# A change to a kernel

A Trainium2 kernel in raw Bass. Each change is traced through the code before it is run; then its result is given, and at the end why.

## The inputs

From the reference program:

~~~python
D_MODEL = 1024
BATCH = 1
SEQ = 256
DEPTH = 2
HEAD_DIM = 64
ROPE_THETA = 10000.0
NORM_EPS = 1e-6
MOBA_HEADS = 8
MOBA_BLOCK = 256
MOBA_TOPK = 3
MOBA_Q_CHUNK = 128
MOBA_WIDTH = MOBA_HEADS * HEAD_DIM
RET_HEADS = 4
RET_QK_DIM = 64
RET_V_DIM = 128
RET_CHUNK = 128
RET_THETA = 10000.0
RET_QK_WIDTH = RET_HEADS * RET_QK_DIM
RET_V_WIDTH = RET_HEADS * RET_V_DIM
EVEN_IN_WIDTH = 3 * MOBA_WIDTH + 2 * RET_QK_WIDTH + 2 * RET_V_WIDTH
EVEN_MIX_WIDTH = MOBA_WIDTH + RET_V_WIDTH
DIL_HEADS = D_MODEL // HEAD_DIM
DIL_PATTERNS = ((128, 1), (512, 4), (2048, 16))
DIL_BLOCK = 128
ODD_IN_WIDTH = 3 * DIL_HEADS * HEAD_DIM
ODD_MIX_WIDTH = DIL_HEADS * HEAD_DIM
MOE_GROUPS = 4
MOE_EXPERTS_PER_GROUP = 8
MOE_EXPERTS = MOE_GROUPS * MOE_EXPERTS_PER_GROUP
MOE_TOPK = 2
MOE_HIDDEN = D_MODEL // 2
MOE_ROW_BLOCK = 128
kernel_name = 'hybrid_moba_retnet_dilated_hmoe'
_drawn_inputs = setup_inputs
def setup_inputs(seed: int = 0) -> dict:
    key = jax.random.key(seed)
    ks = jax.random.split(key, 17)
    n_even = (DEPTH + 1) // 2
    n_odd = DEPTH // 2
    def dense(k, shape, fan_in):
        return jax.random.normal(k, shape, jnp.float32) * (fan_in ** -0.5)
    def gain(k, shape):
        return 1.0 + 0.02 * jax.random.normal(k, shape, jnp.float32)
    return {
        'x': jax.random.normal(ks[0], (BATCH, SEQ, D_MODEL), jnp.float32),
        'mix_norm_even': gain(ks[1], (n_even, D_MODEL)),
        'w_in_even': dense(ks[2], (n_even, D_MODEL, EVEN_IN_WIDTH), D_MODEL),
        'w_out_even': dense(ks[3], (n_even, EVEN_MIX_WIDTH, D_MODEL), EVEN_MIX_WIDTH),
        'mix_norm_odd': gain(ks[4], (n_odd, D_MODEL)),
        'w_in_odd': dense(ks[5], (n_odd, D_MODEL, ODD_IN_WIDTH), D_MODEL),
        'w_out_odd': dense(ks[6], (n_odd, ODD_MIX_WIDTH, D_MODEL), ODD_MIX_WIDTH),
        'ffn_norm': gain(ks[7], (DEPTH, D_MODEL)),
        'w_router_group': dense(ks[8], (DEPTH, D_MODEL, MOE_GROUPS), D_MODEL),
        'b_router_group': 0.01 * jax.random.normal(ks[9], (DEPTH, MOE_GROUPS), jnp.float32),
        'w_router_expert': dense(ks[10], (DEPTH, D_MODEL, MOE_EXPERTS), D_MODEL),
        'b_router_expert': 0.01 * jax.random.normal(ks[11], (DEPTH, MOE_EXPERTS), jnp.float32),
        'w_expert_gate': dense(ks[12], (DEPTH, MOE_EXPERTS, D_MODEL, MOE_HIDDEN), D_MODEL),
        'w_expert_up': dense(ks[13], (DEPTH, MOE_EXPERTS, D_MODEL, MOE_HIDDEN), D_MODEL),
        'w_expert_down': dense(ks[14], (DEPTH, MOE_EXPERTS, MOE_HIDDEN, D_MODEL), MOE_HIDDEN),
        'final_norm': gain(ks[15], (D_MODEL,)),
    }
def setup_inputs(seed=0):
    import zlib
    import numpy as np
    out = dict(_drawn_inputs(seed))
    spreads = {}
    factors = {'mix_norm_odd': 2.889,
     'b_router_group': 3.303,
     'b_router_expert': 3.07,
     'final_norm': 2.862}
    for name, (base, spread) in spreads.items():
        noise = np.random.default_rng([zlib.crc32(name.encode()), seed]).standard_normal(out[name].shape)
        drawn = base * np.exp(spread * noise) if base else spread * noise
        out[name] = jnp.asarray(drawn.astype(out[name].dtype))
    for name, factor in factors.items():
        out[name] = (out[name] * factor).astype(out[name].dtype)
    return out
~~~

## The kernel

This version passes the check below. Parts that the changes do not touch are left out, as marked.

~~~python
from contextlib import ExitStack
import numpy as np
import concourse.bass as bass
from concourse import mybir
F32 = mybir.dt.float32
F32R = mybir.dt.float32r
I32 = mybir.dt.int32
U32 = mybir.dt.uint32
ALU = mybir.AluOpType
ACT = mybir.ActivationFunctionType
AX = mybir.AxisListType
P = 128
D = 1024
SEQ = 256
T = SEQ // P
C = D // P
LAYERS = 2
HEAD = 64
# ... lines 19 to 30 left out
MIX_BEGUN, MIX_TAIL, MIX_LATE = 4, 2, 4
MIX_TURNS = ((0, 0), (0, 1), (0, 2), (0, 3), (0, 4), (0, 5), (0, 6), (1, 0), (0, 7), (1, 1), (1, 2), (1, 4),
             (1, 5), (1, 6), (1, 7), (1, 3))
MIX_TURN = {at: i for i, at in enumerate(MIX_TURNS)}
# ... lines 35 to 46 left out
EXPERTS = 32
GROUPS = 4
SLOTS = 32
GE = 4
GROUPS_OF = EXPERTS // GE
AHEAD = 2
HID = 512
UNITS = 12
PAIR_AT = (0, 2, 4, 6)
DOWN_AT = (8, 9, 10, 11)
KT_AT, QT_AT = 6, 7
HEADS_AT = 8
W_OUT_AT = (9, 10)
SPLIT_AT = 10
MIX_AT = 11
QUARTER = D // 4
MAX_ROUNDS = SEQ // SLOTS
COPIES = 3
FIRST_PIECES = (4, 8)
# ... lines 66 to 71 stand in the diff
UNIT = 4096
CONST_WIDTHS = (
    ("ident", P), ("before", P), ("ones", P), ("iota", 33), ("limits", 7), ("slots", SLOTS),
    ("rope_cos", T * HEAD), ("rope_sin", T * HEAD), ("ret_sin", T * HEAD),
    ("ret_cos", T * HEAD), ("mask0", 3 * P),
    ("decay", RET * 2 * P),
    ("mask1", 3 * P),
)
KEPT_CONSTS = 3 * P + 40 + SLOTS + 3 * T * HEAD
HEAD_CONSTS = T * HEAD + 3 * P
CONST_AT = {}
_at = 0
for _name, _w in CONST_WIDTHS:
    CONST_AT[_name] = (_at, _w)
    _at += _w
CONST_COLS = _at
def shape_constants():
# ... lines 89 to 111 left out
    half = HEAD // 2
    pos = np.arange(SEQ, dtype=f)[:, None]
    inv = (f(1.0) / (f(10000.0) ** (np.arange(half, dtype=f) * f(2.0 / HEAD)))).astype(f)
# ... lines 115 to 119 left out
    freq = (f(1.0) / (f(10000.0) ** np.linspace(0.0, 1.0, half, dtype=f))).astype(f)
# ... lines 121 to 131 left out
class Chain:
    def __init__(self, eng, sem, base=0):
        self.eng, self.sem, self.base, self.n = eng, sem, base, 0
    def link(self, ins):
        self.n += 1
        ins.then_inc(self.sem, 1)
        self.eng.wait_ge(self.sem, self.base + self.n)
def group_no(r, g):
    return r * GROUPS_OF + g
def expert_no(r, g, k):
    return r * EXPERTS + g * GE + k
# ... lines 143 to 145 left out
def build(nc, x, mix_even, w_in_even, w_out_even, mix_odd, w_in_odd, w_out_odd, ffn_norm,
# ... lines 147 to 150 left out
    with ExitStack() as ctx:
        def sb(name, shape, dt=F32):
            return ctx.enter_context(nc.sbuf_tensor(name, shape, dt))
        def sem(name):
            return ctx.enter_context(nc.semaphore(name))
        def sems(name, n):
            return [sem(f"{name}{i}") for i in range(n)]
# ... lines 158 to 162 left out
        ring = sb("ring", [P, UNITS, UNIT])
        h = sb("h", [P, T, D])
        xn_at = next_place()
        xn = sb("xn", [P, T * D])
        scratch_at = next_place()
        scratch = sb("scratch", [P, 1792])
        cst = sb("cst", [P, KEPT_CONSTS])
# ... lines 170 to 176 left out
        banks = ctx.enter_context(nc.psum_tensor("banks", [P, 8, 512], F32))
        psum = [banks[:, i, :] for i in range(8)]
        def const(name, *shape):
            at, w = CONST_AT[name]
            if name in ("ret_cos", "mask0"):
                v = ring[:, HEADS_AT, UNIT - HEAD_CONSTS + at - KEPT_CONSTS:UNIT - HEAD_CONSTS + at - KEPT_CONSTS + w]
            elif name == "mask1":
                v = ring[:, HEADS_AT, UNIT - w:UNIT]
            elif name == "decay":
                v = ring[:, MIX_AT, UNIT - w:UNIT]
            else:
                v = cst[:, at:at + w]
# ... lines 189 to 210 left out
        qT = ring[:, QT_AT, 0:2048].rearrange("p (a s) -> p a s", a=8)
        kT = ring[:, KT_AT, 0:2048].rearrange("p (a s) -> p a s", a=8)
        probT = [xn[:, 384 * i:384 * i + 384] for i in range(4)]
        v_sb = ring[:, HEADS_AT, 0:2048].rearrange("p (t d) -> p t d", t=T)
        prob = [ring[:, HEADS_AT if i < 4 else KT_AT, 2048 + 384 * (i % 4):2048 + 384 * (i % 4) + 384]
                for i in range(PROBS)]
        late_prob = [ring[:, QT_AT, 2048 + 384 * i:2048 + 384 * i + 384] for i in range(HEADS[0] - 3)]
        def head_prob(l, m):
            return prob[m % PROBS] if l else (prob[4], prob[5], *late_prob, prob[0])[m]
        rg = ring[:, KT_AT, 3072:4096].rearrange("p (t d) -> p t d", t=T)
        o_ret = ring[:, MIX_AT, 2048:3072].rearrange("p (t d) -> p t d", t=T)
# ... lines 222 to 239 left out
        gain_row = ring[:, 0, 0:D]
        gain_rows = ring[:, 0, D:2 * D]
# ... lines 242 to 252 left out
        rrstd = small[:, 248:256]
        bnst = small[:, 258:306].rearrange("p (a s) -> p a s", a=2 * RET)
        expg = small[:, 136:144].rearrange("p (t e) -> p t e", t=T)
        half_exp = small[:, 144:146]
        cnt = small[:, 146:148]
        newton = small[:, 258:266]
        posm = sb("posm", [P, T, EXPERTS])
        gate = sb("gate", [P, T, EXPERTS])
        asg = sb("asg", [P, T, EXPERTS])
        limhit = small[:, 184:184 + MAX_ROUNDS - 1]
        x_loaded = sems("x_loaded", T)
        w_begun = sems("w_begun", len(BEGUN))
        const_loaded = sems("const_loaded", 4)
        gain_loaded = sem("gain_loaded")
        router_loaded = sem("router_loaded")
# ... lines 268 to 274 stand in the diff
        out_stored = sem("out_stored")
        squared = sem("squared")
        gained = sem("gained")
        out_ready = sems("out_ready", T)
        var_ready = sem("var_ready")
        pow_ready = sem("pow_ready")
        root_steps = sem("root_steps")
        rstd_ready = sem("rstd_ready")
        xn_scaled = sem("xn_scaled")
        h_turned = sem("h_turned")
        hT_ready = sem("hT_ready")
        hT_copied = sem("hT_copied")
        w_rt_ready = sem("w_rt_ready")
        h_high_ready = sem("h_high_ready")
        w_high_ready = sem("w_high_ready")
# ... lines 290 to 293 left out
        proj_done = sems("proj_done", LAYERS)
        bank_out = [sems(f"bank_out{l}_", 4) for l in range(LAYERS)]
        rot_ready = sem("rot_ready")
        rot_turned = sems("rot_turned", LAYERS)
        qkT_ready = sems("qkT_ready", LAYERS)
        s_done = sems("s_done", LAYERS)
        s_out = sems("s_out", LAYERS)
# ... lines 301 to 303 left out
        p_turned = sems("p_turned", LAYERS)
        pT_even = sems("pT_even", LAYERS)
        pT_odd = sems("pT_odd", LAYERS)
        pair_done = sems("pair_done", LAYERS)
        oT_high = sem("oT_high")
        oT_ready = sems("oT_ready", LAYERS)
        retT_high = sem("retT_high")
        mix_high_ready = sem("mix_high_ready")
        mix_low_ready = sem("mix_low_ready")
        mix_part_used = sem("mix_part_used")
        mix_xn_used = sem("mix_xn_used")
        ret_ready = sem("ret_ready")
        ret_done = sem("ret_done")
        ret_var = sem("ret_var")
        ret_pow = sem("ret_pow")
        ret_normed = sem("ret_normed")
        swish_begun = sem("swish_begun")
        swish_turned = sem("swish_turned")
        swished = sem("swished")
        ret_turned = sem("ret_turned")
# ... lines 324 to 330 stand in the diff
        assigned = sem("assigned")
        placed = sem("placed")
        first_gates = sem("first_gates")
        gate_steps = sem("gate_steps")
        rounds_ready = sem("rounds_ready")
# ... lines 336 to 342 stand in the diff
        gatedT_ready = sems("gatedT_ready", LAYERS)
        gathered = sems("gathered", LAYERS)
        xT_ready = sems("xT_ready", LAYERS)
        gate_up_done = sems("gate_up_done", LAYERS)
        gate_up_out = sems("gate_up_out", LAYERS)
        hid_ready = sems("hid_ready", LAYERS)
        hidT_ready = sems("hidT_ready", LAYERS)
        down_done = sems("down_done", LAYERS)
        y_ready = sems("y_ready", LAYERS)
        sums_begun = sem("sums_begun")
        scattered = sems("scattered", LAYERS)
        h_even_back = sem("h_even_back")
        h_odd_back = sem("h_odd_back")
        dve_moe = sems("dve_moe", LAYERS)
        n_ret = [RET, 0]
# ... lines 358 to 366 left out
        place_bank = [psum[b][:, 0:EXPERTS] for b in (6, 3)]
        block = ctx.enter_context(nc.Block())
        @block.sync
        def _(sp):
            gate_rows = w_gate.rearrange("l e (p c) n -> (l e) p (c n)", c=C)
            up_rows = w_up.rearrange("l e (p c) n -> (l e) p (c n)", c=C)
            down_rows = w_down.rearrange("l e (p j) n -> (l e) p (j n)", p=P)
            def load_pair(l, row, k):
                unit = PAIR_AT[k]
                sp.dma_start(ring[:, unit, :], gate_rows[row]).then_inc(pair_arrived[l][k], 16)
                sp.dma_start(ring[:, unit + 1, :], up_rows[row]).then_inc(pair_arrived[l][k], 16)
            def load_down(l, row, b):
                sp.dma_start(ring[:, DOWN_AT[b], :], down_rows[row]).then_inc(down_arrived[l][b], 16)
            def load_first(l):
                for k in range(GE - 1):
                    for n, rows in enumerate((gate_rows, up_rows)):
# ... lines 383 to 385 left out
                        sp.dma_start(ring[:, PAIR_AT[k] + n, :], rows[l * EXPERTS + k]).then_inc(pair_arrived[l][k], 16)
                row, early = l * EXPERTS + GE - 1, slice(UNIT // 2, UNIT)
                if l:
                    sp.dma_start(ring[:, QT_AT, early], up_rows[row][:, early]).then_inc(pair_arrived[l][GE - 1], 16)
# ... lines 390 to 392 left out
                late = slice(0, UNIT // 2 if l else UNIT)
                sp.dma_start(ring[:, KT_AT, :], gate_rows[row]).then_inc(pair_arrived[l][GE - 1], 16)
                sp.dma_start(ring[:, QT_AT, late], up_rows[row][:, late]).then_inc(pair_arrived[l][GE - 1], 16)
                sp.wait_ge(pair_done[l], HEADS[l] // 2)
                load_down(l, l * EXPERTS, 0)
                sp.wait_ge(mixed, 2 * T * l + T)
                load_down(l, l * EXPERTS + 1, 1)
                inner, outer = slice(1, 3), slice(0, 4, 3)
                for signal, count, quarters in ((mix_rest_used, l + 1, (slice(2, 4), inner)),
                                                (mixed, 2 * T * l + T * 2, (slice(0, 2), outer))):
                    sp.wait_ge(signal, count)
                    for k, q in zip(range(2, GE), quarters):
                        sp.dma_start(ring[:, DOWN_AT[k], :].rearrange("p (a n) -> p a n", a=4)[:, q, :],
                                     down_rows[l * EXPERTS + k].rearrange("p (a n) -> p a n", a=4)[:, q, :])\
                          .then_inc(down_arrived[l][k], 16)
            def next_pair(l, free, expert, k):
                sp.wait_ge(gate_up_done[l], free + 1)
                load_pair(l, l * EXPERTS + expert, k)
# ... lines 411 to 422 stand in the diff
                    next_pair(l, e + AHEAD, at + (GE + AHEAD), (k + AHEAD) % GE)
                with sp.Fori(0, GROUPS_OF - 2) as g:
                    for k in range(GE):
                        step(r * EXPERTS + GE * g + k, GE * g + k, k)
                for e in range(EXPERTS - 8, EXPERTS - 6):
                    step(r * EXPERTS + e, e, e % GE)
            def load_across(l, r):
                for k in range(6):
                    e = r * EXPERTS + k - 6
                    next_down(l, e, EXPERTS - AHEAD + k if k < AHEAD else k - AHEAD, (k + AHEAD) % GE)
                    next_pair(l, e + AHEAD, k, k % GE)
            def load_w_out(l, n):
                sp.dma_start(ring[:, W_OUT_AT[n], :].rearrange("p (c n) -> p c n", c=C),
                             w_out[l][0].rearrange("(c p) n -> p c n", p=P)[:, :, 512 * n:512 * n + 512])\
                  .then_inc(w_arrived[6 + n], 16)
# ... lines 438 to 446 left out
            more = None
            for l in range(LAYERS):
                w_in_v = w_in[l][0].rearrange("(c p) n -> p c n" if l else "(p c) n -> p c n", c=C)
                for j in range(NW):
                    if l:
                        sp.wait_ge(gate_up_done[l - 1], expert_no(more, GROUPS_OF - 1, j // 2) + 1)
                    b = BLOCKS[l][j]
                    block, source = ring[:, j, :].rearrange("p (c n) -> p c n", c=C), w_in_v[:, :, 512 * b:512 * b + 512]
                    if j == 0:
                        for i, begun in enumerate(w_begun):
                            part = slice(*BEGUN[i])
# ... lines 458 to 461 left out
                        if l == 0:
                            sp.dma_start(cst[:, P:], consts[:, P:KEPT_CONSTS]).then_inc(const_loaded[1], 16)
# ... lines 464 to 467 left out
                    if l == 0 and j == 2:
                        for name, first in (("ret_cos", KEPT_CONSTS), ("mask0", KEPT_CONSTS + T * HEAD),
                                            ("decay", KEPT_CONSTS + HEAD_CONSTS)):
                            sp.dma_start(const(name), consts[:, first:first + CONST_AT[name][1]])\
# ... lines 472 to 482 left out
                if l:
                    first = CONST_AT["mask1"][0]
                    sp.wait_ge(down_done[l - 1], expert_no(more, GROUPS_OF - 1, 0) + 1)
                    sp.dma_start(const("mask1"), consts[:, first:first + 3 * P]).then_inc(const_loaded[3], 16)
                    sp.wait_ge(down_done[l - 1], expert_no(more, GROUPS_OF - 1, 1) + 1)
                load_w_out(l, 0)
                load_first(l)
                row = l * EXPERTS + GE
                for i, end in enumerate(FIRST_PIECES):
                    if end < C:
                        sp.wait_ge(piece_used, (len(FIRST_PIECES) - 1) * l + i + 1)
                    else:
                        sp.wait_ge(gate_up_done[l], 1)
                    cols = slice(512 * (FIRST_PIECES[i - 1] if i else 0), 512 * end)
                    for n, rows in enumerate((gate_rows, up_rows)):
                        sp.dma_start(ring[:, PAIR_AT[0] + n, cols], rows[row][:, cols]).then_inc(pair_arrived[l][0], 16)
                next_pair(l, 1, 1 + GE, 1)
                sp.wait_ge(rounds_ready, l + 1)
                more = sp.value_load(rounds_i[0:1, l:l + 1], min_val=0, max_val=MAX_ROUNDS - 1)
                with sp.If(more > 0):
                    with sp.Fori(0, more) as r:
# ... lines 504 to 511 stand in the diff
            sp.wait_ge(out_stored, T * 16)
        @block.gpsimd
        def _(pool):
            pool.memset(half_exp, -0.5).then_inc(pow_ready, 1)
            pool.wait_ge(pow_ready, 1)
            def rsqrt_norm(ph):
                for t in range(T):
                    one = slice(t, t + 1)
                    pool.wait_ge(var_ready, T * ph + t + 1)
                    pool.tensor_tensor(rstd[:, one], var[:, one], half_exp[:, 0:1], ALU.pow).then_inc(pow_ready, 1)
                    if ph % 2:
                        steps = ROOT_STEPS * (T * (ph // 2) + t)
                        pool.wait_ge(pow_ready, T * ph + t + 2)
                        pool.tensor_tensor(newt[:, one], rstd[:, one], rstd[:, one], ALU.mult).then_inc(root_steps, 1)
# ... lines 526 to 531 left out
            def gates(l):
# ... lines 533 to 543 left out
                step(pool.tensor_tensor(chosen, chosen, weight.unsqueeze(3).broadcast_to([P, T, 2, EXPERTS]),
                                        ALU.mult))
                step(pool.tensor_tensor(gate[:, :, 0:EXPERTS], chosen[:, :, 0, :], chosen[:, :, 1, :], ALU.add))
# ... lines 547 to 570 left out
        def _(act):
            def square(ph, t, half):
                if ph % 2:
                    unused = mix_bank(1, t)[:, :] if half else psum[4 + t][:, :]
                else:
                    unused = xn_t[:, t, 512 * half:512 * half + 512]
                act.activation(unused, h[:, t, 512 * half:512 * half + 512],
                               ACT.Square, scale=D ** -0.5, accum_out=sq[:, t, half:half + 1]).then_inc(squared, 1)
            def copy_qkT(l, s):
# ... lines 580 to 582 left out
                cols = slice(P * t, P * t + P)
# ... lines 584 to 587 left out
                if q_pairs:
                    a, n = q_pairs
                    last = act.copy(qT[:, a:a + n, cols], src[:, 0:n, :])
                if k_pairs:
                    a, n = k_pairs
                    last = act.copy(kT[:, a:a + n, cols], src[:, 4 - n:4, :])
                last.then_inc(qkT_ready[l], 1)
            def exponentials(l, m):
                act.wait_ge(s_out[l], m + 1)
                b = head_prob(l, m)
                for t, cols in ((0, slice(0, P)), (1, slice(P, 3 * P))):
                    last = act.activation(b[:, cols], b[:, cols], ACT.Exp, bias=negm[:, m, t:t + 1], scale=-1.0,
# ... lines 600 to 609 left out
                act.copy(o_high[:, a, :], psum[4 + a % 2][:, 0:SEQ]).then_inc(oT_high, 1)
            def split_mix(l, n, i):
                c = i
                if i == 0:
                    act.wait_ge(w_arrived[6 + n], 16 * (l + 1))
                if (n, i) in MIX_WAITS:
                    act.wait_ge(mix_part_used, l * MIX_PARTS + MIX_WAITS[n, i])
                if n and i == 0:
                    act.wait_ge(pair_done[l], HEADS[l] // 2)
                if (n, i) == (1, 6):
                    act.wait_ge(mixed, 2 * T * l + T)
                act.copy(mix_high(n, i), ring[:, W_OUT_AT[n], 512 * c:512 * c + 512]).then_inc(mix_high_ready, 1)
            def silu_inputs(l, e, first=False):
                act.wait_ge(gate_up_done[l], e + 1)
                if not first:
# ... lines 625 to 632 stand in the diff
            def group(l, r, g, last=False):
                for k in range(GE):
                    e = expert_no(r, g, k)
                    spreading = last and l == LAYERS - 1 and k < T
# ... lines 637 to 643 stand in the diff
                    if not last or k < GE - AHEAD:
                        silu_inputs(l, e + AHEAD)
            def split_hT(l, t, q):
                act.wait_ge(h_turned, 4 * (2 * l) + (2 * q + t if l else 2 * t + q) + 1)
                act.copy(h_high[:, 4 * q:4 * q + 4, P * t:P * t + P],
                         turn_bank(2 * l, t, q)[:, :].rearrange("p (a s) -> p a s", a=4)).then_inc(h_high_ready, 1)
            def split_chunks(l, j, first_c, last_c):
                for c in range(first_c, last_c):
                    u = C * j + c
                    if j == 0 and c < len(w_begun):
                        act.wait_ge(w_begun[c], 16 * (l + 1))
                    elif c in (0, C // 2):
                        act.wait_ge(w_arrived[j], 16 * (l + 1))
                    if u >= PARTS:
                        before_j, before_c = divmod(u - PARTS, C)
# ... lines 659 to 662 left out
                    act.activation(w_high[u % PARTS], ring[:, j, 512 * c:512 * c + 512], ACT.Copy,
# ... lines 664 to 677 left out
            act.dma_start(cst[:, 0:P], consts[:, 0:P]).then_inc(const_loaded[0], 16)
            act.dma_start(gains[:, 0, :], mix[0][0].rearrange("(p c) -> p c", c=C)).then_inc(gain_loaded, 16)
            for l in range(LAYERS):
                for j in range(NW + 1):
# ... lines 682 to 701 left out
                    if j == 0:
                        for t in range(T):
# ... lines 704 to 708 left out
                            for half in range(2):
                                parts(4 + 2 * t + half, 5 + 2 * t + half)
                                square(2 * l, t, half)
# ... lines 712 to 763 left out
                for t in range(T):
# ... lines 765 to 769 left out
                    for half in range(2):
                        c = slice(C // 2 * half, C // 2 * half + C // 2)
# ... lines 772 to 779 left out
                for k in range(AHEAD):
                    silu_inputs(l, k, first=(k == 0))
                act.wait_ge(rounds_ready, l + 1)
                more = act.value_load(rounds_i[0:1, l:l + 1], min_val=0, max_val=MAX_ROUNDS - 1)
                with act.If(more > 0):
                    with act.Fori(0, more) as r:
# ... lines 786 to 788 left out
                with act.Fori(0, GROUPS_OF - 1) as g:
                    group(l, more, g)
                group(l, more, GROUPS_OF - 1, last=True)
# ... lines 792 to 794 left out
                act.wait_ge(scattered[l], (more + 1) * EXPERTS)
# ... lines 796 to 799 left out
                else:
                    for half in range(2):
                        if half:
                            act.wait_ge(gained, 2)
                        cols = slice(2 * QUARTER * half, 2 * QUARTER * half + 2 * QUARTER)
                        for t in range(T):
                            act.activation(h[:, t, cols].rearrange("p (q n) -> p q n", q=2), acc_half[half][:, t, :, :],
                                           ACT.Square, scale=D ** -0.5,
                                           accum_out=sq[:, t, half:half + 1]).then_inc(squared, 1)
# ... lines 809 to 814 left out
        def _(pe):
            def keep_warm(n, data, bank=None):
                bank = psum[7] if bank is None else bank
                for _ in range(n):
                    pe.matmul(bank[:, 0:data.shape[1]], data[:, 0:P], data, start=True, stop=True)
# ... lines 820 to 853 left out
            def retention_scores(n):
                if n >= 2:
                    pe.wait_ge(ret_ready, n - 1)
                bank, rows = psum[n % 2], slice(HEAD * (n % 2), HEAD * (n % 2) + HEAD)
                q, k = qT[rows, 4 + n // 2, :], kT[rows, 4 + n // 2, :]
                pe.matmul(bank[:, 0:2 * P], k[:, 0:P], q, start=True, stop=True, tile_position=(rows.start, 0))
                pe.matmul(bank[:, 2 * P:3 * P], k[:, P:SEQ], q[:, P:SEQ], start=True, stop=True,
                          tile_position=(rows.start, 0)).then_inc(s_done[0], 1)
            def scores(l, m):
# ... lines 863 to 866 left out
                heads = [(score_bank(l, n), slice(HEAD * (n % 2), HEAD * (n % 2) + HEAD)) for n in (m, m + 1)]
                q, k = qT[:, m // 2, :], kT[:, m // 2, :]
                for bank, rows in heads:
                    pe.matmul(bank[:, 0:P], q[rows, 0:P], k[rows, 0:P], start=True, stop=True,
                              tile_position=(rows.start, 0))
                for bank, rows in heads:
                    pe.matmul(bank[:, P:3 * P], q[rows, P:SEQ], k[rows, :], start=True, stop=True,
                              tile_position=(rows.start, 0)).then_inc(s_done[l], 1)
# ... lines 875 to 894 left out
            def values(l, a):
# ... lines 896 to 902 left out
                for kt in range(T):
                    for m in (2 * a, 2 * a + 1):
                        lo = HEAD * (m % 2)
                        cols = slice(P * kt, SEQ)
                        pT = probT[m % 4][:, 0:SEQ] if kt == 0 else probT[m % 4][:, SEQ:SEQ + P]
                        last = pe.matmul(bank[lo:lo + HEAD, cols], v_sb[:, kt, HEAD * m:HEAD * m + HEAD], pT,
# ... lines 909 to 929 left out
            def gate_up(l, r, g, k, first=False):
                e = expert_no(r, g, k)
                if not first:
                    pe.wait_ge(gate_up_out[l], e)
                pe.wait_ge(pair_arrived[l][k], (group_no(r, g) + 1) * 32 + (0 if first else EXTRA_LOADS[l].get(k, 0) * 16))
                if k == 0:
                    pe.wait_ge(xT_ready[l], group_no(r, g) * 2 + 1)
                for c in range(C):
                    if k == 0 and c == C // 2:
                        pe.wait_ge(xT_ready[l], group_no(r, g) * 2 + 2)
                    for j in range(4):
                        last = pe.matmul(
                            psum[6][32 * j:32 * j + 32, 0:2 * P].rearrange("p (a s) -> p a s", a=2),
                            xT[:, c, SLOTS * k:SLOTS * k + SLOTS],
                            ring[:, PAIR_AT[k]:PAIR_AT[k] + 2, 512 * c + P * j:512 * c + P * j + P],
                            start=(c == 0), stop=(c == C - 1), tile_position=(0, 32 * j))
# ... lines 946 to 963 stand in the diff
                            ring[:, DOWN_AT[k], D * j + QUARTER * q:D * j + QUARTER * q + QUARTER],
                            start=(j == 0), stop=(j == 3), tile_position=(0, 32 * q))
                last.then_inc(down_done[l], 1)
            def scatter(l, e, last_expert):
                pe.wait_ge(gatedT_ready[l], e + 1)
                pe.wait_ge(y_ready[l], e + 1)
                for t in range(T):
                    for q in range(4):
                        rows = slice(32 * q, 32 * q + 32)
                        last = pe.matmul(acc[q][:, t, :], gatedT[rows, P * t:P * t + P], y_sb[rows, :],
                                         start=False, stop=last_expert and t == T - 1, tile_position=(32 * q, 0))
                last.then_inc(scattered[l], 1)
            def start_sums(q):
                last = pe.matmul(acc[q], ident, h[:, :, QUARTER * q:QUARTER * q + QUARTER], start=True, stop=False)
                if q == 3:
                    last.then_inc(sums_begun, 1)
            def spread_gains(half):
                if half:
                    pe.wait_ge(gain_copied, half)
                else:
                    pe.wait_ge(fin_loaded, 16)
                keep_warm(2, cst[:, 0:512], psum[5])
                pe.matmul(psum[5][:, :], const("ones")[0:1, :], gain_row[0:1, 512 * half:512 * half + 512],
                          start=True, stop=True).then_inc(gain_spread, 1)
            def group(l, r, g, after):
                for k in range(GE):
# ... lines 990 to 1000 stand in the diff
                    elif after:
                        gate_up(l, *after, k - (GE - AHEAD))
                    if k == GE - AHEAD - 1 and after:
                        gather(l, group_no(*after))
            def mix_product(l, n, t, places):
                for i in places:
                    c = i
                    if n == 0 or t == 0:
                        pe.wait_ge(mix_low_ready, len(MIX_TURNS) * l + MIX_TURN[n, i] + 1)
                    cols = slice(P * t, P * t + P)
                    high, low = o_high[:, c, cols], o_low[:, (c + C // 2) % C, cols]
                    out = mix_bank(n, t)[:, :]
                    pe.matmul(out, high, mix_high(n, i), start=(i == MIX_FIRST[n]), stop=False)
                    pe.matmul(out, low, mix_high(n, i), start=False, stop=False)
# ... lines 1015 to 1051 left out
            keep_warm(2, ring[:, HEADS_AT, 0:512])
# ... lines 1053 to 1057 left out
            for l in range(LAYERS):
# ... lines 1059 to 1146 left out
                gate_up(l, 0, 0, 0, first=True)
# ... lines 1148 to 1153 left out
                more = pe.value_load(rounds_i[0:1, l:l + 1], min_val=0, max_val=MAX_ROUNDS - 1)
                with pe.If(more > 0):
                    with pe.Fori(0, more) as r:
                        with pe.Fori(0, GROUPS_OF - 1) as g:
                            group(l, r, g, (r, g + 1))
                        group(l, r, GROUPS_OF - 1, (r + 1, 0))
                with pe.Fori(0, GROUPS_OF - 1) as g:
                    group(l, more, g, (more, g + 1))
                group(l, more, GROUPS_OF - 1, None)
                if l < LAYERS - 1:
                    keep_warm(1, cst[:, 0:512], psum[5])
                    for q in range(2):
                        for t in range(T):
                            pe.wait_ge(h_even_back, 3 if q else t + 1)
                            pe.wait_ge(h_odd_back, 3 if q else t + 1)
                            turn_part(2 * l + 2, t, q)
# ... lines 1170 to 1175 stand in the diff
                dve.scalar_tensor_tensor(out=var[:, one], in0=sq[:, t, 0:1], scalar=EPS, in1=sq[:, t, 1:2],
                                         op0=ALU.add, op1=ALU.add).then_inc(var_ready, 1)
            def inverse_root(ph, t):
                one, link = slice(t, t + 1), norm_link
                dve.wait_ge(pow_ready, T * ph + t + 2)
                link(dve.scalar_tensor_tensor(out=newt[:, one], in0=rstd[:, one], scalar=var[:, one],
                                              in1=rstd[:, one], op0=ALU.mult, op1=ALU.mult))
                link(dve.tensor_scalar(newt[:, one], newt[:, one], -0.5, 1.5, ALU.mult, ALU.add))
                if ph == 0:
                    link(dve.scalar_tensor_tensor(out=neg_rstd[:, one], in0=rstd[:, one], scalar=-1.0,
                                                  in1=newt[:, one], op0=ALU.mult, op1=ALU.mult))
                dve.tensor_tensor(rstd[:, one], rstd[:, one], newt[:, one], ALU.mult).then_inc(rstd_ready, 1)
                dve.wait_ge(rstd_ready, T * ph + t + 1)
            def split_columns(l, t, q):
                dve.wait_ge(h_high_ready, 4 * l + 2 * q + t + 1)
                part = (slice(None), slice(4 * q, 4 * q + 4), slice(P * t, P * t + P))
                dve.tensor_tensor(h_low[part], turn_bank(2 * l, t, q)[:, :].rearrange("p (a s) -> p a s", a=4),
                                  h_high[part], ALU.subtract).then_inc(hT_ready, 1)
            def split_chunks(l, j, first_c, last_c):
                for c in range(first_c, last_c):
                    u = C * j + c
                    dve.wait_ge(w_high_ready, l * NW * C + u + 1)
                    dve.scalar_tensor_tensor(out=w_low[u % PARTS], in0=ring[:, j, 512 * c:512 * c + 512],
                                             scalar=gains[:, 2 * l, c:c + 1], in1=w_high[u % PARTS],
                                             op0=ALU.mult, op1=ALU.subtract).then_inc(w_low_ready, 1)
            def swish(t, half, link):
                dve.wait_ge(swish_begun, t + 1)
                e = rg[:, t, 256 * half:256 * half + 256]
# ... lines 1204 to 1234 left out
            def head_max(l, m):
# ... lines 1236 to 1241 left out
                for t, cols in ((0, slice(0, P)), (1, slice(P, 3 * P))):
                    last = dve.tensor_tensor_reduce(head_prob(l, m)[:, cols], score_bank(l, m)[:, cols], mask[:, cols],
# ... lines 1244 to 1272 left out
            def retained_gate(t, heads, link):
                if t == 0:
                    dve.wait_ge(swished, T)
                for n in heads:
                    cols = slice(P * n, P * n + P)
                    last = dve.scalar_tensor_tensor(out=o_ret[:, t, cols], in0=psum[6 + t][:, cols],
                                                    scalar=rstat[:, t, n, 0:1], in1=rg[:, t, cols],
# ... lines 1280 to 1295 left out
            def route(l, t, link):
# ... lines 1297 to 1308 left out
                link(dve.tensor_tensor(chosen[:, t, :, :],
                                       const("iota")[:, 0:EXPERTS].unsqueeze(1).broadcast_to([P, 2, EXPERTS]),
                                       idx_u[:, T + t, 0:2].unsqueeze(2).broadcast_to([P, 2, EXPERTS]), ALU.is_equal))
# ... lines 1312 to 1356 left out
            def hidden(l, e, k, first=False):
                chain = Chain(dve, dve_moe[l], e * SILU_LINKS)
                dve.wait_ge(gate_up_out[l], e + 1)
                if not first:
# ... lines 1361 to 1370 left out
            def group(l, r, g, after, between=None):
                for k in range(GE):
                    e = expert_no(r, g, k)
# ... lines 1374 to 1376 left out
                    elif after:
                        gate_slots(l, ahead, GE * after[1] + ahead)
                    if k == GE - AHEAD - 1 and after:
                        dve.wait_ge(gated_ready[l], GE * group_no(*after))
                        if between:
                            between()
                        choose_slots(l, group_no(*after), GE * after[1])
                    if k < GE - AHEAD or after:
                        hidden(l, e + AHEAD, ahead)
                    if k == GE - AHEAD - 1 and after:
                        columns(l, group_no(*after))
            dve.memset(ring[:, HEADS_AT, 0:512], 0.0).then_inc(warm_ready, 1)
            dve.memset(w_rt[:, :, :, GROUPS:FINE_AT], 0.0)
            norm_link(dve.memset(b_rt[:, :, GROUPS:FINE_AT], -FAR))
            for l in range(LAYERS):
                def low_mix(n, i):
                    c = i
                    dve.wait_ge(mix_high_ready, len(MIX_TURNS) * l + MIX_TURN[n, i] + 1)
                    dve.tensor_tensor(mix_low[n][:, c, :], ring[:, W_OUT_AT[n], 512 * c:512 * c + 512], mix_high(n, i),
                                      ALU.subtract).then_inc(mix_low_ready, 1)
                def low_oT(a):
# ... lines 1398 to 1404 stand in the diff
                split_columns(l, 1, 0)
                split_chunks(l, 0, 1, 4)
                for t in range(T):
                    split_columns(l, t, 1)
                split_chunks(l, 0, 4, C)
                for t in range(T):
                    variance(2 * l, t, 2 * t + 2)
                for j in range(1, NW + 1):
                    if j == 1:
                        split_chunks(l, j, 0, 2)
                        for t in range(T):
                            inverse_root(2 * l, t)
                    if j < NW:
                        split_chunks(l, j, 2 if j == 1 else 0, ROTATE_AT[0])
                    if j == NW - 1:
# ... lines 1420 to 1483 left out
                        if m < HEADS[l]:
                            head_max(l, m)
                        if 0 < m <= HEADS[l]:
                            head_sum(l, m - 1, link)
                        if 0 <= m - LAG < HEADS[l] and (m - LAG) % 2:
                            copy_pT(l, m - LAG)
                        if m in low_pair:
                            low_oT(low_pair[m])
                        if 0 <= m - HEADS[l] - 4 < MIX_TAIL:
                            low_mix(*MIX_TURNS[MIX_BEGUN + m - HEADS[l] - 4])
                for at in MIX_TURNS[MIX_BEGUN + MIX_TAIL:-MIX_LATE]:
                    low_mix(*at)
                if l == 0:
                    dve.wait_ge(router_loaded, ROUTER_LOADS * 16)
                    for n in range(LAYERS):
# ... lines 1499 to 1505 stand in the diff
                    dve.tensor_tensor(hv, hv, mix_bank(n, t)[:, :], ALU.add).then_inc(mix_added, 1)
                late = MIX_TURNS[-MIX_LATE:]
                for t in range(T):
                    low_mix(*late[t])
                    add_mixed(0, t)
                for at in late[T:]:
                    low_mix(*at)
                add_mixed(1, 0)
                variance(2 * l + 1, 0, 3)
                add_mixed(1, 1)
                variance(2 * l + 1, 1, 4)
                route_logits(l, 0, route_link)
                route(l, 0, route_link)
                route_logits(l, 1, route_link)
                first_choice(l, 0)
                route(l, 1, route_link)
# ... lines 1522 to 1524 left out
                places(l, route_link)
                columns(l, 0)
                count_rounds(l, route_link)
                dve.wait_ge(sums_begun, l + 1)
                for k in range(AHEAD):
                    hidden(l, k, k, first=(k == 0))
# ... lines 1531 to 1535 left out
                more = dve.value_load(rounds_i[0:1, l:l + 1], min_val=0, max_val=MAX_ROUNDS - 1)
                with dve.If(more > 0):
                    with dve.Fori(0, more) as r:
                        def next_round():
                            dve.tensor_scalar(posm[:, :, 0:EXPERTS], posm[:, :, 0:EXPERTS], -float(SLOTS), None,
# ... lines 1541 to 1545 left out
                with dve.Fori(0, GROUPS_OF - 1) as g:
                    group(l, more, g, (more, g + 1))
                group(l, more, GROUPS_OF - 1, None)
# ... lines 1549 to 1551 left out
                dve.wait_ge(scattered[l], (more + 1) * EXPERTS)
# ... lines 1553 to 1559 left out
            for q in (2, 3, 0, 1):
                if q < 2:
                    dve.wait_ge(squared, squares + T)
                cols = slice(QUARTER * q, QUARTER * q + QUARTER)
                dve.tensor_tensor(xn_t[:, :, cols], acc[q], gain_rows[:, cols].unsqueeze(1).broadcast_to([P, T, QUARTER]),
# ... lines 1565 to 1575 left out
            cols = slice(2 * QUARTER, D)
            for t in range(T):
                dve.tensor_scalar(xn_t[:, t, cols], xn_t[:, t, cols], rstd[:, t:t + 1], None, ALU.mult)\
# ... lines 1579 to 1582 left out
def kernel(**inputs):
# ... lines 1584 to 1593 left out
    args.append(nc.dram_tensor("out_0", (1, SEQ, D), F32, kind="ExternalOutput").ap())
# ... lines 1595 to 1597 left out
~~~

## The check

Each version is built for the chip and then run in the instruction-level simulator with its race detector on. The run must end, and the outputs must be finite and agree with the reference within bounds. A version can fail by a data race, a semaphore race, a deadlock, NaN or inf, wrong values, a read of memory that it has not written, or a refusal by the build. The simulator fills memory that was never written with NaN and refuses most reads of bytes that still belong to an earlier tile. The race detector takes semaphore waits and drains, with what follows from them, as order. Queue order serves between TensorE's matmuls and transposes, except in the row-tile case below; on another engine it does not order a compute instruction's write after an earlier compute instruction's read, whatever the distance. It also counts as data races, when nothing orders them, two engines on one PSUM bank and 32-partition quadrant, reads included; two matmuls from different row tiles of one tiling mode into one bank and quadrant; and two Pool instructions in which different Q7 cores both read or both write the same 16 partitions, the cores being counted from each operand's start partition. A wait on an engine's compute instruction covers its earlier compute instructions. Most reads of SBUF or PSUM bytes last written under another tensor's name are refused, padding included.

## Change 1, to the kernel above

~~~diff
--- before.py
+++ after.py
@@ -66,6 +66,8 @@
 EXTRA_LOADS = [{0: 2 * len(FIRST_PIECES) - 2, GE - 1: l} for l in range(LAYERS)]
 EXTRA_DOWNS = {2: 1, 3: 1}
 BEGUN = ((0, 1), (1, 2), (2, 4))
+LAST_DOWNS = ((GE - 2, ((0, 3, None), (3, 4, 0))), (GE - 1, ((0, 2, None), (2, 3, 1), (3, 4, 2))))
+LATE_ROWS = {GE - 2: {3: 0}, GE - 1: {2: 1, 3: 2}}
 OWN = 512
 EPS = 1e-6
 FAR = 3.0e38
@@ -268,7 +270,7 @@
         w_arrived = sems("w_arrived", 8)
         pair_arrived = [sems(f"pair_arrived{l}_", GE) for l in range(LAYERS)]
         down_arrived = [sems(f"down_arrived{l}_", GE) for l in range(LAYERS)]
-        down_rest = sem("down_rest")
+        down_rest = sems("down_rest", 3)
         fin_loaded = sem("fin_loaded")
         gain_spread = sem("gain_spread")
         gain_copied = sem("gain_copied")
@@ -324,7 +326,7 @@
         retT_ready = sem("retT_ready")
         mixed = sem("mixed")
         mix_added = sem("mix_added")
-        dve_attn = sems("dve_attn", LAYERS)
+        dve_attn = sem("dve_attn")
         logits_done = sem("logits_done")
         gmax_ready = sem("gmax_ready")
         gexp_done = sem("gexp_done")
@@ -336,7 +338,7 @@
         piece_used = sem("piece_used")
         mix_rest_used = sem("mix_rest_used")
         round_begun = sems("round_begun", LAYERS)
-        dve_route = sems("dve_route", LAYERS)
+        dve_route = sem("dve_route")
         onehot_ready = sems("onehot_ready", LAYERS)
         gated_ready = sems("gated_ready", LAYERS)
         gated_turned = sems("gated_turned", LAYERS)
@@ -411,12 +413,14 @@
             def next_down(l, free, expert, b):
                 sp.wait_ge(down_done[l], free + 1)
                 load_down(l, l * EXPERTS + expert, b)
-            def load_last_down(l, free):
-                sp.wait_ge(down_done[l], free + 1)
-                for half, arrived in enumerate((down_arrived[l][GE - 1], down_rest)):
-                    cols = slice(2 * D * half, 2 * D * half + 2 * D)
-                    sp.dma_start(ring[:, DOWN_AT[GE - 1], cols], down_rows[(l + 1) * EXPERTS - 1][:, cols])\
-                      .then_inc(arrived, 16)
+            def load_last_downs(l, free):
+                for k, pieces in LAST_DOWNS:
+                    sp.wait_ge(down_done[l], free + k - (GE - 2) + 1)
+                    rows = down_rows[(l + 1) * EXPERTS - GE + k]
+                    for first, end, rest in pieces:
+                        arrived = down_arrived[l][k] if rest is None else down_rest[rest]
+                        cols = slice(D * first, D * end)
+                        sp.dma_start(ring[:, DOWN_AT[k], cols], rows[:, cols]).then_inc(arrived, 16)
             def load_rest(l, r):
                 def step(e, at, k):
                     next_down(l, e, at + GE, k)
@@ -504,8 +508,7 @@
                         load_rest(l, r)
                         load_across(l, r + 1)
                 load_rest(l, more)
-                next_down(l, more * EXPERTS + EXPERTS - 6, EXPERTS - 2, GE - 2)
-                load_last_down(l, more * EXPERTS + EXPERTS - 5)
+                load_last_downs(l, more * EXPERTS + EXPERTS - 6)
             for t in range(T):
                 sp.wait_ge(out_ready[t], 2)
                 sp.dma_start(out[0, P * t:P * t + P, :], xn_t[:, t, :]).then_inc(out_stored, 16)
@@ -625,8 +628,10 @@
                     act.wait_ge(hid_ready[l], e)
                 act.activation(eg, psum[6][:, 0:P], ACT.Exp, scale=-1.0)
                 act.copy(gu, psum[6][:, 0:2 * P]).then_inc(gate_up_out[l], 1)
-            def finish_expert(l, e):
+            def finish_expert(l, e, last_expert=False):
                 act.wait_ge(gated_turned[l], e + 1)
+                if last_expert:
+                    act.wait_ge(scattered[l], e)
                 act.copy(gatedT, psum[7][:, 0:SEQ]).then_inc(gatedT_ready[l], 1)
                 act.wait_ge(down_done[l], e + 1)
                 act.copy(y_sb, psum[4][:, 0:QUARTER]).then_inc(y_ready[l], 1)
@@ -637,7 +642,7 @@
                     if spreading and k == 0:
                         act.wait_ge(gate_up_done[l], e + 1)
                         act.dma_start(gain_row[0:1, :], final_norm.partition_broadcast(1)).then_inc(fin_loaded, 16)
-                    finish_expert(l, e)
+                    finish_expert(l, e, last and k == GE - 1)
                     if spreading:
                         act.wait_ge(gain_spread, k + 1)
                         act.copy(gain_rows[:, 512 * k:512 * k + 512], psum[5][:, :]).then_inc(gain_copied, 1)
@@ -946,18 +951,21 @@
                     if first and c + 1 in FIRST_PIECES[:-1]:
                         last.then_inc(piece_used, 1)
                 last.then_inc(gate_up_done[l], 1)
-            def down(l, r, g, k, in_halves=False):
+            def turn_gated(l, r, g, k):
                 e = expert_no(r, g, k)
                 pe.wait_ge(gated_ready[l], e + 1)
                 for t in range(T):
                     last = pe.transpose(psum[7][:, P * t:P * t + P],
                                         gated[k][:, t, :, :].rearrange("p b s -> p (b s)"), ident)
                 last.then_inc(gated_turned[l], 1)
+            def down(l, r, g, k, last_group=False):
+                e = expert_no(r, g, k)
+                late = LATE_ROWS.get(k, {}) if last_group else {}
                 pe.wait_ge(hidT_ready[l], e + 1)
                 pe.wait_ge(down_arrived[l][k], (group_no(r, g) + 1 + EXTRA_DOWNS.get(k, 0)) * 16)
                 for j in range(4):
-                    if j == 2 and in_halves:
-                        pe.wait_ge(down_rest, 16 * (l + 1))
+                    if j in late:
+                        pe.wait_ge(down_rest[late[j]], 16 * (l + 1))
                     for q in range(4):
                         last = pe.matmul(
                             psum[4][32 * q:32 * q + 32, 0:QUARTER], hidT[k][:, 32 * j:32 * j + 32],
@@ -990,11 +998,18 @@
                     e = expert_no(r, g, k)
                     if k == GE - AHEAD and after:
                         pe.wait_ge(xT_ready[l], group_no(*after) * 2 + 2)
-                    down(l, r, g, k, in_halves=not after and k == GE - 1)
+                    if after or k < GE - 1:
+                        turn_gated(l, r, g, k)
+                    down(l, r, g, k, last_group=not after)
+                    if not after and k == GE - 2:
+                        pe.wait_ge(gatedT_ready[l], e + 1)
+                        turn_gated(l, r, g, GE - 1)
                     scatter(l, e, not after and k == GE - 1)
                     if k < GE - AHEAD:
                         if not after and l == LAYERS - 1:
                             spread_gains(k)
+                            if k == T - 1:
+                                keep_warm(2, cst[:, 0:512])
                         elif not after:
                             keep_warm(4, cst[:, 0:512], psum[5])
                         gate_up(l, r, g, k + AHEAD)
@@ -1170,6 +1185,8 @@
         @block.vector
         def _(dve):
             norm_link = Chain(dve, dve_norm).link
+            attn_link = Chain(dve, dve_attn).link
+            route_link = Chain(dve, dve_route).link
             def variance(ph, t, squares):
                 one = slice(t, t + 1)
                 dve.wait_ge(squared, 4 * ph + squares)
@@ -1398,7 +1415,7 @@
                     dve.wait_ge(oT_high, l * HEADS[0] // 2 + a + 1)
                     dve.tensor_tensor(o_low[:, (a + C // 2) % C, :], psum[4 + a % 2][:, 0:SEQ], o_high[:, a, :],
                                       ALU.subtract).then_inc(oT_ready[l], 1)
-                link = Chain(dve, dve_attn[l]).link
+                link = attn_link
                 split_columns(l, 0, 0)
                 if l == 0:
                     split_chunks(l, 0, 0, 1)
@@ -1499,7 +1516,6 @@
                         last = dve.tensor_tensor(w_rt[:, n, :, :], w_rt[:, n, :, :],
                                                  gains_rt[:, n, :].unsqueeze(2).broadcast_to([P, C, ROUTES]), ALU.mult)
                     last.then_inc(w_rt_ready, 1)
-                route_link = Chain(dve, dve_route[l]).link
                 def add_mixed(n, t):
                     dve.wait_ge(mixed, 2 * T * l + 2 * n + t + 1)
                     hv = h[:, t, 512 * n:512 * n + 512]
~~~

### Trace

1. The hunks in order.
- Constants: `LAST_DOWNS` and `LATE_ROWS` are added. They give pieces of the `DOWN_AT[2]` and `DOWN_AT[3]` units.
- `down_rest` becomes three semaphores. `dve_attn` and `dve_route` go from one per layer to one each.
- SP: `load_last_downs` replaces the final `next_down` and `load_last_down`.
- ACT: `finish_expert` gets a `scattered[l]` wait for the last expert.
- PE: `turn_gated` (bank 7) is split from `down` (bank 4), and `down` waits per late row.
- PE `group`: expert 31's transpose moves ahead of `scatter` of expert 30, and `keep_warm` into bank 7 is added in the last layer.
- DVE: `attn_link` and `route_link` are made once, outside the layer loop.

2. Semaphore budget. Two are added for `down_rest`, one is removed from `dve_attn` and one from `dve_route`. The net is zero, so the limit of 256 that the Trainium skill's overview gives is no nearer. `GE` is defined above the new constants.

3. Which rows and slots do the last loads touch? `free` is `more * 32 + 26`.
- For k=2 the wait is `down_done >= free + 1`, which means expert 26 is done. Expert 26 = 4·6+2 is the last user of slot 2. The row is `(l+1)*32 - 4 + 2`, which is expert 30, as before.
- For k=3 the wait is `free + 2`, so expert 27 is done. The row is expert 31.
- Pieces for k=2 are columns 0:3072 and 3072:4096. For k=3 they are 0:2048, 2048:3072 and 3072:4096. Both sets cover all 4096 columns once.

4. Does each matmul wait for its own columns? `down` reads `D * j + QUARTER * q`, so row j is columns 1024j to 1024j+1023.
- At k=2, rows 0 to 2 are covered by `down_arrived[l][2]`, and j=3 waits for `down_rest[0]`.
- At k=3, rows 0 and 1 are covered by `down_arrived[l][3]`. j=2 waits for `down_rest[1]` and j=3 for `down_rest[2]`.

The `down_arrived` target `(group_no + 1 + 1) * 16` still matches: two pieces in `load_first`, then one 16 per later group.

5. Could an early engine increment of one piece satisfy another's wait? The Trainium skill's DMA page warns that two DMAs in flight on one semaphore can do this. Here each piece of a slot has its own semaphore. Layer 0 raises each `down_rest` to 16 and layer 1 to 32. Layer 1's pieces follow `down_done[1]`, long after PE passed the wait for 16. This closes on `16 * (l + 1)`.

6. Is the late-row wait used in the right group only? `last_group=not after` is true only for `group(l, more, GROUPS_OF - 1, None)`. The extra-round loop passes `(r + 1, 0)`, and `load_across` fills whole units there. The two sides agree for `more` 0 and above.

7. Could later writers of units 10 and 11 overtake the rest pieces? PE waits on all three `down_rest` semaphores before the last `down_done` and `scattered`. ACT starts next-layer work only after its wait for that last `down_done` in `finish_expert`, and DVE's `split_chunks` follows ACT's `w_high_ready`; the rest of their next-layer work comes after `scattered[l] >= (more + 1) * EXPERTS`. The transfers have landed by then.

8. PE order in the last group, with `more` = 0.
- k=0: turn 28, down 28, scatter 28, gate_up 30.
- k=1: turn 29, down 29, scatter 29, gate_up 31.
- k=2: turn 30, down 30, wait `gatedT_ready >= 31`, turn 31, scatter 30.
- k=3: down 31, scatter 31.

Expert 31 is turned exactly once: the k=3 turn is skipped by `if after or k < GE - 1`.

9. Does turn 31 overwrite bank 7 while ACT reads expert 30's transpose? The copy into `gatedT` raises `gatedT_ready` to 31 on completion, and PE waits for 31 first. No bank collision arises with that copy.

10. Can ACT's next copy overwrite `gatedT` while scatter 30 reads it? Formerly turn 31 came after scatter 30, so `gated_turned` implied it. Now `gated_turned` reaches 32 before scatter 30, and that implication is gone. The added `act.wait_ge(scattered[l], e)` has e=31, which is reached only when scatter 30 completes. The TensorE page says matmuls complete in program order, so the increment on the last one covers all eight. `y_sb`, written later in the same function, is covered by the same wait.

11. Bank 4: down 31 writes it after scatter 30 has waited on `y_ready >= 31`, which is ACT's completed read of expert 30's result. Down 30 follows scatter 29's wait on `y_ready >= 30`. Both close.

12. Is there a cycle? ACT for expert 30 needs `gated_turned` 31 and `down_done` 31, both raised by PE before its new wait for `gatedT_ready` 31. ACT then raises `gatedT_ready` and `y_ready` to 31. PE needs `gated_ready` 32. The producer inside `gate_slots` and the Pool is left out. The printed DVE loop runs the slot work two experts ahead, and expert 31's comes beside `hidden(l, e + AHEAD, ahead)` at k=1. The `hidden` call there needs gate_up 31, which PE issued at k=1. ACT at expert 31 waits on scatter 30, whose inputs are then all present. Down 31 needs `hidT_ready` 32, from the same k=1 work. No printed wait closes a loop.

13. The new `keep_warm(2, cst[:, 0:512])` has no bank, so it takes `psum[7]` columns 0:512. It stands at k=1 after scatter 29, which waited on `gatedT_ready >= 30`, so ACT's read of bank 7 is over. The next writer there is turn 30, on TensorE; both use full row tiles, so queue order serves. A gather in bank 7 would have been copied out before the `xT_ready` waits PE already passed, and the last group issues none. `cst` has 840 columns, so 0:512 is inside, loaded and finite. Nothing reads the product.

14. Does its `start=True` clear an open accumulation? The zero region is the 2 KiB bank times the written quadrants. The open sums are in `acc[q]`, each filling a whole bank with T·256 = 512 columns, so none shares bank 7 with the transposes. The transposes overwrite, so cleared bits do no harm.

15. Do the shared chains count correctly over two layers? `Chain.n` grows with each traced link, and base is 0. Layer 1 waits continue from layer 0's total on the same semaphore, as `norm_link` does. A use inside a dynamic loop would break this in layer 1. The visible loop part `next_round` shows no link before its left-out lines, and `round_begun` exists for rounds. The printed uses of `route_link` are all outside the `Fori`. `add_mixed` does not use `route_link`, so moving its definition up is harmless.

16. At the layer end, scatter 31 waits on `gatedT_ready` and `y_ready` 32, so bank 7 and bank 4 are read out before the turns of the next layer. This is independent of the moved transpose.

17. No fault follows from the printed lines. The riskiest new access is ACT's write of `gatedT` for the last expert against scatter 30's read; `act.wait_ge(scattered[l], e)` closes it. The bank 7 overwrite is closed by `pe.wait_ge(gatedT_ready[l], e + 1)`. The remaining doubt lies in the left-out producer of `gated_ready` and in left-out uses of the chains. The forecast is a pass.

Verdict before the run: it passes the check (chance of passing: 91 in 100).

### Result

The version passed the check. It also gave the right result on a Trainium2 chip.

## Why change 1 passed

A near version failed with a data race:

~~~text
PsumBankConflict: PSUM bank conflict (core 0): PE WRITE(banks) and the earlier Activation READ(banks) both use PSUM bank 7, partitions 0-31, and nothing orders them: the earlier instruction is Activation instruction #261 and engine PE is only synchronized with Activation instructions through #258.
Prior Instruction I-1359 : ACT TensorCopy wait:S[gated_turned0]>=R[Activation_tmp_1340] out=[dt.float32@h_set+1024:[[2048, 128], [1, 256]]] in=[dt.float32@banks_set+3584:[[4096, 128], [1, 256]]]  update:S[gatedT_ready0]++1
[cut]
~~~

From that version to this one:

~~~diff
--- before.py
+++ after.py
@@ -1003,4 +1003,5 @@
                     down(l, r, g, k, last_group=not after)
                     if not after and k == GE - 2:
+                        pe.wait_ge(gatedT_ready[l], e + 1)
                         turn_gated(l, r, g, GE - 1)
                     scatter(l, e, not after and k == GE - 1)
~~~

The risk lies in moving expert 31's transposes ahead of `scatter` of expert 30. They write bank 7, where ACT reads expert 30's transposes in `act.copy(gatedT, psum[7][:, 0:SEQ])`. In the old order `scatter` of expert 30 came first, and its `pe.wait_ge(gatedT_ready[l], e + 1)` ordered that read before the next transposes. The change repeats the wait before `turn_gated(l, r, g, GE - 1)`: with `more` = 0, e = 30 and the target is 31, raised by that copy's completion.

The near version lacks this line. Its message names the ACT copy #261, waiting on `gated_turned0` and updating `gatedT_ready0`, against a PE write in bank 7, partitions 0-31, with PE synchronized only through #258. The PE instruction is not named; likely it is the early transpose, since the added wait stands directly before it. The deciding rule, unordered engines on one bank and quadrant, is in the message and in the Trainium skill's PSUM page, which reports a hardware error for real overlap. The near version on a chip: not run.

The reverse hazard is ACT writing `gatedT` for expert 31 while `scatter` of expert 30 reads it. The order of turn and scatter no longer covers it; `act.wait_ge(scattered[l], e)`, with e = 31, does. Its omission: not run.

The trace in hindsight. The forecast was right. Step 9 decided it: the wait for `gatedT_ready` 31 precedes the early turn, which is exactly what the near version lacks. Step 10 closed the reverse hazard on `gatedT` with the `scattered` wait, also correctly counted. Steps 12 and 15 rested on left-out lines for the producer of `gated_ready` and for further chain uses; step 13 guessed at the gather's bank, and step 14 inferred the layout of `acc` from its uses. The pass settles for the checked run that no deadlock or chain miscount occurs; whether extra rounds were exercised is not shown.

To carry over. When a PE write into a shared PSUM bank is hoisted above a block, list the waits in that block that protected the bank's last reader, and also what the later position implied for readers of the buffer copied out of it; each needs a wait that covers it.
